# Two-layer mixer block: retention, local attention, gated recurrence, dense and expert feed-forward

A Trainium2 kernel in raw Bass, and a series of changes to it. Each change is traced through the code, then its result is given.

The kernel runs two layers over two row groups of 128, with hand-written semaphores between the engines. In each layer the tensor engine multiplies the normalised rows by 18 weight panels into PSUM banks 0 to 3, and the scalar engine evacuates them; panels 12 to 17 become the two halves of `gates` for three branches. Retention, windowed attention and a gated recurrence built by `products` over doubling block sizes give the branch outputs, which `project` multiplies by weights and `gated` sums into `merged`. Layer 0 ends in a dense feed-forward; layer 1 routes to 8 experts whose gated sums the vector engine accumulates in `ff_y`. The sync engine streams weights through three ring slots, and `link` and `own` make the vector engine wait for its own earlier writes.

## The inputs

The reference program's inputs, by name, type and shape:

~~~text
x_prompt: float32 [1, 128, 1024]
x_sample: float32 [1, 128, 1024]
c: float32 [1, 1024]
cache_na_k: float32 [1, 2, 128, 4, 128]
cache_na_v: float32 [1, 2, 128, 4, 128]
state_ret: float32 [1, 2, 2, 4, 128, 128]
state_hgrn: float32 [1, 2, 2, 4, 128, 128]
c_ctx: float32 [1024]
w_mod: float32 [2, 1024, 6144]
b_mod: float32 [2, 6144]
norm_g: float32 [2, 4, 1024]
w_in: float32 [2, 1024, 9216]
ret_decay: float32 [2, 2, 4]
na_rpb: float32 [2, 4, 15, 31]
hg_lb: float32 [2, 2, 512]
hg_norm: float32 [2, 512]
w_br: float32 [2, 3, 512, 1024]
w_o: float32 [2, 1024, 1024]
w_ffn_gu: float32 [1, 1024, 5632]
w_ffn_down: float32 [1, 2816, 1024]
w_router: float32 [1, 1024, 8]
w_exp_gu: float32 [1, 8, 1024, 5632]
w_exp_down: float32 [1, 8, 2816, 1024]
~~~

## The kernel

This version passes the check below. Parts that the changes do not touch are left out, as marked.

~~~python
from contextlib import ExitStack
import numpy as np
import concourse.bass as bass
from concourse import mybir
F32 = mybir.dt.float32
I32 = mybir.dt.int32
U32 = mybir.dt.uint32
ALU = mybir.AluOpType
ACT = mybir.ActivationFunctionType
AX_X = mybir.AxisListType.X
P = 128
D = 1024
KD = D // P
W = 512
H = 4
HD = W // H
L = 2
E = 8
FF = 2816
FS = 256
NFS = FF // FS
NMOD = 48
NWIN = 18
GRID_W, NA_COLS = 64, 16
EPS, F_MIN = 1e-6, 1e-30
SLOTS = 3
SLAB = KD * 2 * FS + 2 * D
NLEV = 7
CONST_W = {"ident": P, "cos": HD, "sin": HD, "above": P, "below": P, "mask_above": P, "mask_below": P,
           "ramp_up": P, "ramp_down": P, "window": P, "iota8": 8, "half": 2, "age": 2, "ones": 1}
CONST_AT = {}
# ... lines 32 to 35 left out
NCONST = _at
BR_AFTER = {13: 0, 15: 1, 17: 2}
STAGED = [0, 1, 4, 5, 7, 8, 9]
# ... lines 39 to 60 left out
def program(nc, x, c_t, b_mod_t, norm_t, lb_t, decay, hgn, rpb, cache_kt, cache_v, s_ret, s_hg, router, consts, levels,
# ... lines 62 to 64 left out
    with ExitStack() as ctx:
        def sb(name, width, dt=F32):
            return ctx.enter_context(nc.sbuf_tensor(name, [P, width], dt))[:, :]
        def sem(name):
            return ctx.enter_context(nc.semaphore(name))
# ... lines 70 to 96 left out
        pT1 = u2[:, 4 * D:5 * D].rearrange("p (s h t) -> p s h t", s=2, h=H)
        hq, f_pre, f_suf, k_f, k_b, f_sufx = (u1[:, i * D:(i + 1) * D] for i in range(6))
        b_prex, q_lev, k_lev = (u2[:, i * D:(i + 1) * D] for i in range(3))
        hatt = u2[:, 4 * D:5 * D]
        act_s = u1[:, 0:2 * W].rearrange("p (t c) -> p t c", t=2)[:, :, 0:FS]
        act_v = u1[:, D:2 * D].rearrange("p (b t c) -> p b t c", b=2, t=2)
        act_T = u1[:, 2 * D:3 * D].rearrange("p (b t j m) -> p b t j m", b=2, t=2, j=2)
        ff_y = u1[:, 3 * D:5 * D].rearrange("p (t c) -> p t c", t=2)
        brT = sb("brT", 2 * D).rearrange("p (b g k t) -> p b g k t", b=2, g=2, k=4)
        br = sb("br", 2 * D).rearrange("p (b g c) -> p b g c", b=2, g=2)
        state0 = sb("state0", 2 * W).rearrange("p (d h c) -> p d h c", d=2, h=H)
        ckT = sb("ckT", W).rearrange("p (h t) -> p h t", h=H)
        cv = sb("cv", W)
        state_out = sb("state_out", 2 * W)
        level_mask = sb("level_mask", 8 * P, I32).rearrange("p (v t) -> p v t", v=8)
        con = sb("con", NCONST)
        hgn_sb = sb("hgn_sb", W)
        rout_w = sb("rout_w", KD * E).rearrange("p (k e) -> p k e", k=KD)
        cond = sb("cond", KD * 2).rearrange("p (k g) -> p k g", k=KD)
        bm = sb("bm", L * NMOD).rearrange("p (l n) -> p l n", l=L)
        ng = sb("ng", L * 4 * KD).rearrange("p (l n k) -> p l n k", l=L, n=4)
        modc = sb("modc", NMOD * 2).rearrange("p (m k g) -> p m k g", m=6, k=KD)
        lbr = sb("lbr", L * 8).rearrange("p (l n) -> p l n", l=L)
        lbw = sb("lbw", 6 * 8).rearrange("p (n c) -> p n c", n=6)
        lb = sb("lb", L * 8).rearrange("p (l n) -> p l n", l=L)
        olb = sb("olb", L * 8).rearrange("p (l n) -> p l n", l=L)
        dec = sb("dec", L * 8)
# ... lines 124 to 134 left out
        negmax = sb("negmax", 8)
        psums = sb("psums", 8)
        pinv = sb("pinv", 8)
        rl = sb("rl", 2 * E).rearrange("p (g e) -> p g e", g=2)
        rmax = sb("rmax", 2 * 8).rearrange("p (g e) -> p g e", g=2)
        ridx = sb("ridx", 2 * 8, U32).rearrange("p (g e) -> p g e", g=2)
        rif = sb("rif", 2 * 8).rearrange("p (g e) -> p g e", g=2)
        rw = sb("rw", 2 * 8).rearrange("p (g e) -> p g e", g=2)
        rgate = sb("rgate", E * 2)
        r1 = sb("r1", 2 * E).rearrange("p (g e) -> p g e", g=2)
        ps = ctx.enter_context(nc.psum_tensor("ps", [P, 8, 512], F32))
        def con_(name):
            return con[:, CONST_AT[name]:CONST_AT[name] + CONST_W[name]]
        ident = con_("ident")
        s_const = sem("constants_loaded")
        s_x = sem("x_loaded")
        slab_in = [sem(f"slab_in{s}") for s in range(SLOTS)]
        s_bias = sem("bias_loaded")
        s_cache = sem("cache_loaded")
# ... lines 154 to 250 left out
        def released(key):
            kind, l, i = key
            return {"mod": (mod_done, 12 * l + i + 1), "win": (win_done, NWIN * l + i + 1),
                    "br": (pr_done, 6 * l + 2 * i + 2), "wo": (wo_done, 2 * l + i + 1),
                    "ffn": (down_done, i + 1)}[kind]
        @block.sync
        def _(sp):
            source = {"mod": w_mod, "win": w_in, "br": w_br, "wo": w_o, "ffn": w_ff}
            def load(key):
                s, _, before = plan[key]
                if before is not None:
                    sp.wait_ge(*released(before))
                src = source[key[0]][key[1], key[2]]
                sp.dma_start(ring[s][:, 0:src.shape[1]], src).then_inc(slab_in[s], 16)
            def load_expert(e, i):
                sp.dma_start(ring[i % SLOTS], w_ff[e + 1, i]).then_inc(slab_in[i % SLOTS], 16)
            for l in range(L):
                for i in range(SLOTS):
                    load(("mod", l, i))
                with sp.Fori(1, 12 // SLOTS) as t:
                    for s in range(SLOTS):
                        sp.wait_ge(mod_done, t * SLOTS + (12 * l + s - SLOTS + 1))
                        sp.dma_start(ring[s][:, 0:KD * 512], w_mod[l, t * SLOTS + s]).then_inc(slab_in[s], 16)
                for key in layer_slabs(l)[12:]:
                    if key[0] != "skip":
                        load(key)
                if l == 0:
                    for i in range(NFS):
                        load(("ffn", 0, i))
            for s in range(SLOTS):
                sp.wait_ge(*released(before0[s]))
                load_expert(0, s)
            def rest_of(e):
                for i in range(SLOTS, NFS):
                    sp.wait_ge(down_done, e * NFS + (NFS + i - SLOTS + 1))
                    load_expert(e, i)
            with sp.Fori(0, E - 1) as e:
                rest_of(e)
                for s in range(SLOTS):
                    sp.wait_ge(down_done, e * NFS + (NFS + max(i for i in range(NFS) if i % SLOTS == s) + 1))
                    load_expert(e + 1, s)
            rest_of(E - 1)
            for q in (s_kout, s_vout, s_srout, s_shout):
                sp.wait_ge(q, 16 * L)
            sp.wait_ge(s_yout, 16)
        @block.gpsimd
        def _(pool):
            for dst, src in ((con, consts), (cond, c_t), (bm, b_mod_t), (ng, norm_t), (lbr, lb_t), (dec, decay),
                             (rout_w, router), (level_mask, levels)):
                pool.dma_start(dst, src).then_inc(s_const, 16)
            pool.dma_start(x_sb, x).then_inc(s_x, 16)
            def power(out, in_, done, n):
                pool.tensor_tensor(out, in_, con_("half")[:, 0:1].broadcast_to([P, n]), ALU.pow).then_inc(done, 1)
            for l in range(L):
                if l:
                    pool.wait_ge(pr_read, 6 * l)
                pool.dma_start(bias, rpb[l]).then_inc(s_bias, 16)
                if l:
                    pool.wait_ge(pv_done, l)
                    pool.wait_ge(ho_done, l)
                pool.dma_start(ckT, cache_kt[l]).then_inc(s_cache, 16)
                pool.dma_start(cv, cache_v[l]).then_inc(s_cache, 16)
                pool.dma_start(state0, s_ret[l]).then_inc(s_sret, 16)
                if l:
                    pool.wait_ge(br_ready, 3 * l)
                pool.dma_start(hgn_sb, hgn[l]).then_inc(s_hgn, 16)
                if l == 0:
                    pool.wait_ge(s_const, 16 * 8)
                pool.wait_ge(ms_ready, 4 * l + 1)
                power(rs, ms, rs_ready, 2)
                pool.wait_ge(kd_ready, 1)
                pool.wait_ge(win_read, NWIN * l + 2)
                for d in range(2):
                    for h in range(H):
                        last = pool.tensor_scalar(kdec[:, d, h * HD:(h + 1) * HD], stage[:, 1, 0, h * HD:(h + 1) * HD],
                                                  kd[:, l, d, h:h + 1], None, ALU.mult)
                last.then_inc(kdec_ready, 1)
                pool.wait_ge(ve_ready, l + 1)
                power(hrs, hms, rsr_ready, 8)
                pool.wait_ge(win_read, NWIN * l + 6)
                pool.dma_start(new_k[l], stage[:, 1, 0, :]).then_inc(s_kout, 16)
                pool.wait_ge(win_read, NWIN * l + 7)
                pool.dma_start(new_v[l], nv[:, 0, :]).then_inc(s_vout, 16)
                pool.wait_ge(rst_read, l + 1)
                pool.dma_start(new_ret[l], state_out).then_inc(s_srout, 16)
                pool.wait_ge(ro_done, l + 1)
                pool.dma_start(state0, s_hg[l]).then_inc(s_shg, 16)
                pool.wait_ge(hms_ready, l + 1)
                power(hrs, hms, hrs_ready, 8)
                pool.wait_ge(hst_read, l + 1)
                pool.dma_start(new_hg[l], state_out).then_inc(s_shout, 16)
                for n in (1, 2, 3):
                    pool.wait_ge(ms_ready, 4 * l + n + 1)
                    power(rs, ms, rs_ready, 2)
            pool.wait_ge(x_new, 2 * L)
            pool.dma_start(y, x_sb).then_inc(s_yout, 16)
        @block.scalar
        def _(act):
            A = nc.scalar.activation
            chain = [0]
            def link(ins):
                chain[0] += 1
                ins.then_inc(act_step, 1)
                act.wait_ge(act_step, chain[0])
# ... lines 355 to 359 left out
            link(A(lgw[:, 0, :], lgw[:, 0, :], ACT.Exp, scale=-1.0))
            A(lgw[:, 0, :], lgw[:, 0, :], ACT.Ln, bias=con_("ones")).then_inc(declog_ready, 1)
            act.wait_ge(kdx_ready, 1)
            A(kd, kd, ACT.Exp).then_inc(kdexp_ready, 1)
# ... lines 364 to 371 left out
            def turn_read(l, n):
                w = 4 * l + 2 * (n == 2)
                for g in range(2):
# ... lines 375 to 379 left out
                    ins.then_inc(ht_act, 1)
            def post_norm(l, n, src):
                for g in range(2):
                    ins = A(xn[:, g, :], src[g], ACT.Square, accum_out=ss[:, g:g + 1])
                ins.then_inc(sq_ready, 1)
                act.wait_ge(rs_ready, 4 * l + n + 1)
                for g in range(2):
                    ins = A(xn[:, g, :], src[g], ACT.Copy, scale=rs[:, g:g + 1])
                ins.then_inc(post_read, 1)
            def softmax(l, lgt, off, done, ready):
# ... lines 390 to 396 left out
            def panel(l, j):
                act.wait_ge(win_done, NWIN * l + j + 1)
                func = ACT.Copy
                if j in STAGED:
# ... lines 401 to 408 left out
                    if j == 7:
                        func = ACT.Silu
                elif j in (2, 10):
                    dst = [rv_hi[:, g, :] for g in range(2)]
                elif j in (3, 11):
                    if j == 11:
                        act.wait_ge(br_ready, 3 * l + 1)
                    dst = [rg_hg[:, g, :] for g in range(2)]
                    func = ACT.Silu
                elif j == 6:
                    if l:
                        act.wait_ge(s_vout, 16 * l)
                    dst = [nv[:, g, :] for g in range(2)]
                else:
                    if j == 12:
                        act.wait_ge(na1_read, l + 1)
                    elif j > 13:
                        act.wait_ge(pr_read, 6 * l + j - 13)
                    o = 512 * (j % 2)
                    dst = [gates[:, g, o:o + 512] for g in range(2)]
                    func = ACT.Sigmoid
                for g in range(2):
                    ins = A(dst[g], ps[:, 2 * (j % 2) + g, :], func)
                ins.then_inc(win_read, 1)
            def ffn(tiles, base, first=0):
                for i in range(NFS + 1):
                    if i:
                        act.wait_ge(at_done, base + i)
                        A(act_T[:, (i - 1) % 2].rearrange("p t j m -> p t (j m)"), ps[:, 6:8, 0:FS], ACT.Copy)\
                            .then_inc(actT_ready, 1)
                    if i < NFS:
                        for t in range(tiles):
                            act.wait_ge(gu_done, 2 * base + 2 * i + t + 1)
                            if i:
                                act.wait_ge(act_ready, 2 * base + 2 * i + t - 1)
                            A(act_s[:, t, :], ps[:, 4 + t, 0:FS], ACT.Silu).then_inc(sil_ready, 1)
            for l in range(L):
                squares_x(l, 0)
                act.wait_ge(lg_ready, 1)
                if l:
                    act.wait_ge(pr_read, 6 * l)
                for d in range(2):
                    for h in range(H):
                        A(ratt[:, d, h, :], con_(("above", "below")[d]), ACT.Exp, scale=lg[:, l, d, h:h + 1])
                        ins = A(q_dec[:, d, h, :], con_(("ramp_up", "ramp_down")[d]), ACT.Exp,
                                scale=lg[:, l, d, h:h + 1])
                ins.then_inc(exps_ready, 1)
                act.wait_ge(mod_ready, l + 1)
                turn_read(l, 0)
                for j in range(NWIN):
# ... lines 459 to 467 left out
                        softmax(l, lg0, 0, max0_ready, p0_ready)
                    if j in (9, 10):
                        q = j - 4
                        act.wait_ge(t_done, 7 * l + q + 1)
                        dst = (f_pre, f_suf)[q - 5].rearrange("p (g c) -> p g c", g=2)
                        A(dst, ps[:, 6:8, :], ACT.Sigmoid).then_inc(t_read_act, 1)
                act.wait_ge(ho_done, l + 1)
                for g in range(2):
                    for h in range(H):
                        ins = A(f_pre[:, (4 * g + h) * HD:(4 * g + h + 1) * HD], ps[:, 6 + g, h * HD:(h + 1) * HD], ACT.Square,
                                accum_out=hss[:, 4 * g + h:4 * g + h + 1])
                ins.then_inc(hsq_ready, 1)
                act.wait_ge(ks_done, l + 1)
                A(q_lev.rearrange("p (b c) -> p b c", b=2), ps[:, 4:6, :], ACT.Copy).then_inc(ks_read, 1)
                act.wait_ge(hst_done, l + 1)
                act.wait_ge(s_srout, 16 * (l + 1))
                A(state_out.rearrange("p (b c) -> p b c", b=2), ps[:, 4:6, :], ACT.Copy).then_inc(hst_read, 1)
                act.wait_ge(wo_done, 2 * l + 2)
                post_norm(l, 1, [ps[:, 2 * g:2 * g + 2, :].rearrange("p b c -> p (b c)") for g in range(2)])
                squares_x(l, 2)
                turn_read(l, 2)
                if l == 0:
                    ffn(2, 0)
                    act.wait_ge(down_done, NFS)
                    post_norm(l, 3, [ps[:, 2 * g:2 * g + 2, :].rearrange("p b c -> p (b c)") for g in range(2)])
                else:
                    act.wait_ge(rdiff_ready, 1)
                    A(rw[:, :, 1:2], rw[:, :, 1:2], ACT.Exp).then_inc(rexp_ready, 1)
                    with act.Fori(0, E) as e:
                        ffn(2, e * NFS + NFS)
                    act.wait_ge(acc_read, E + 1)
                    post_norm(l, 3, [ff_y[:, g, :] for g in range(2)])
        @block.tensor
        def _(pe):
            mm = nc.tensor.matmul
            def slab(key, blocks):
                s, u, _ = plan[key]
                pe.wait_ge(slab_in[s], 16 * (u + 1))
                return ring[s][:, 0:KD * 512].rearrange("p (k c) -> p k c", k=blocks)
            def modulation(l):
# ... lines 508 to 511 left out
                with pe.Fori(0, 12 // SLOTS) as t:
                    for s in range(SLOTS):
                        pe.wait_ge(slab_in[s], t * 16 + 16 * (plan[("mod", l, s)][1] + 1))
                        w = ring[s][:, 0:KD * 512].rearrange("p (k c) -> p k c", k=KD)
                        for c in range(4):
                            out = ps[:, 0, bass.ds(t * (8 * SLOTS) + (8 * s + 2 * c), 2)]
                            for k in range(KD):
                                ins = mm(out, w[:, k, c * P:(c + 1) * P], cond[:, k, :], start=(k == 0), stop=(k == KD - 1))
                        ins.then_inc(mod_done, 1)
            def turn_rows(l, n):
# ... lines 522 to 527 left out
                    ins.then_inc(xt_done, 1)
            def panel(l, j):
                w = slab(("win", l, j), KD)
                if j == 0:
                    pe.wait_ge(ht_dve, 4 * l + 2)
                    pe.wait_ge(ht_act, 4 * l + 2)
                    pe.wait_ge(mod_ready, l + 1)
                elif j >= 2:
                    pe.wait_ge(win_read, NWIN * l + j - 1)
                if j >= 14:
                    pe.wait_ge(pr_read, 6 * l + j - 13)
                for g in range(2):
                    for k in range(KD):
                        ins = mm(ps[:, 2 * (j % 2) + g, :], hT[:, g, k, :], w[:, k, :], start=(k == 0), stop=(k == KD - 1))
                ins.then_inc(win_done, 1)
            def turn_panel(l, q):
                pe.wait_ge(win_read, NWIN * l + STAGED[q] + 1)
                if q < 2:
                    pe.wait_ge(rope_ready, 2 * l + q + 1)
                if 1 <= q <= 5:
                    pe.wait_ge(t_read_dve, 5 * l + q)
                elif q == 6:
                    pe.wait_ge(t_read_act, 2 * l + 1)
                for g in range(2):
                    src = rope[:, 0, :] if (q < 2 and g == 1) else stage[:, q % 2, g, :]
                    for h in range(H):
                        ins = nc.tensor.transpose(ps[:, 6 + g, h * P:(h + 1) * P], src[:, h * HD:(h + 1) * HD], ident)
                ins.then_inc(t_done, 1)
            def turn_heads(l, n, src, bank):
                pe.wait_ge(br_ready, 3 * l + n + 1)
                for g in range(2):
                    for h in range(H):
                        ins = nc.tensor.transpose(ps[:, bank + g, h * P:(h + 1) * P], src[:, g, h * HD:(h + 1) * HD], ident)
                ins.then_inc(brt_done, 1)
            def level(l, v):
# ... lines 563 to 568 left out
                for u in range(8):
                    ins = mm(ps[:, 6 + u // 4, (u % 4) * P:(u % 4 + 1) * P], k_lev[:, u * P:(u + 1) * P],
                             q[:, u * P:(u + 1) * P], start=True, stop=True)
                ins.then_inc(lev_done, 1)
            def project(l, n):
                w = slab(("br", l, n), 4)
                pe.wait_ge(brt_read, 3 * l + n + 1)
                pe.wait_ge(win_read, NWIN * l + 14 + 2 * n)
                for half in range(2):
                    for g in range(2):
                        for k in range(4):
                            ins = mm(ps[:, 2 * half + g, :], brT[:, n % 2, g, k, :], w[:, k, half * 512:(half + 1) * 512],
                                     start=(k == 0), stop=(k == 3))
                    ins.then_inc(pr_done, 1)
            def turn_merged(l):
                pe.wait_ge(merged_ready, l + 1)
                pe.wait_ge(hst_read, l + 1)
                for g in range(2):
                    for k in range(KD):
                        ins = nc.tensor.transpose(ps[:, 4 + 2 * g + k // 4, (k % 4) * P:(k % 4 + 1) * P],
                                                  merged[:, g, k * P:(k + 1) * P], ident)
                    ins.then_inc(mt_done, 1)
            def output(l):
                pe.wait_ge(mt_read, 2 * l + 2)
                pe.wait_ge(pr_read, 6 * l + 6)
                for half in range(2):
                    w = slab(("wo", l, half), KD)
                    for g in range(2):
                        for k in range(KD):
                            ins = mm(ps[:, 2 * g + half, :], hT[:, g, k, :], w[:, k, :], start=(k == 0), stop=(k == KD - 1))
                    ins.then_inc(wo_done, 1)
            def gate_rows(l, n, m):
                if n == 1:
                    pe.wait_ge(actT_ready, NFS if l == 0 else NFS * (E + 1))
                    pe.wait_ge(act_ready, 2 * (NFS if l == 0 else NFS * (E + 1)))
                for g in range(2):
                    for k in range(KD):
                        col = modc[:, m, k, g:g + 1].broadcast_to([P, P])
                        ins = mm(ps[:, 4 + 2 * g + k // 4, (k % 4) * P:(k % 4 + 1) * P], col, ident, start=True, stop=True)
                ins.then_inc(gb_done, 1)
            def ffn(tiles, base, slot_wait, acc_wait):
                for i in range(NFS + 1):
                    if i:
                        pe.wait_ge(act_ready, 2 * base + 2 * i)
                        for t in range(tiles):
                            for j in range(2):
                                ins = nc.tensor.transpose(ps[:, 6 + t, j * P:(j + 1) * P],
                                                          act_v[:, (i - 1) % 2, t, j * P:(j + 1) * P], ident)
                        ins.then_inc(at_done, 1)
                    if i < NFS:
                        slot_wait(i)
                        w = ring[i % SLOTS][:, 0:KD * 512].rearrange("p (k c) -> p k c", k=KD)
                        for t in range(tiles):
                            for k in range(KD):
                                ins = mm(ps[:, 4 + t, :], hT[:, t, k, :], w[:, k, :], start=(k == 0), stop=(k == KD - 1))
                            ins.then_inc(gu_done, 1)
                    if i:
                        w = ring[(i - 1) % SLOTS][:, KD * 512:SLAB].rearrange("p (k c) -> p k c", k=2)
                        pe.wait_ge(actT_ready, base + i)
                        if i == 1:
                            acc_wait()
                        for t in range(tiles):
                            for half in range(2):
                                for j in range(2):
                                    ins = mm(ps[:, 2 * t + half, :], act_T[:, (i - 1) % 2, t, j, :],
                                             w[:, j, half * 512:(half + 1) * 512],
                                             start=(i == 1 and j == 0), stop=(i == NFS and j == 1), skip_group_check=True)
                        ins.then_inc(down_done, 1)
# ... lines 637 to 717 left out
            def recurrence_out(l):
# ... lines 719 to 738 left out
                for d in range(2):
                    for h in range(H):
                        hc = slice(h * HD, (h + 1) * HD)
                        ins = mm(ps[:, 4 + d, hc], q_lev[:, d * W + h * HD:d * W + (h + 1) * HD], rv_hi[:, 0, hc],
                                 start=True, stop=True)
                ins.then_inc(hst_done, 1)
                turn_heads(l, 2, br[:, 0], 6)
            for l in range(L):
# ... lines 747 to 761 left out
                if l == 0:
                    ffn(2, 0, lambda i: slab(("ffn", 0, i), KD), lambda: pe.wait_ge(post_read, 1))
                else:
                    for g in range(2):
                        for k in range(KD):
                            ins = mm(ps[:, 0, g * E:(g + 1) * E], hT[:, g, k, :], rout_w[:, k, :], start=(k == 0), stop=(k == KD - 1))
                    ins.then_inc(rlog_done, 1)
                    pe.wait_ge(rcopy_ready, 1)
                    with pe.Fori(0, E) as e:
                        ffn(2, e * NFS + NFS,
                            lambda i: pe.wait_ge(slab_in[i % SLOTS], e * (16 * per_expert[i % SLOTS])
                                                 + 16 * (uses0[i % SLOTS] + i // SLOTS + 1)),
                            lambda: pe.wait_ge(acc_read, e + 1))
                gate_rows(l, 1, 5)
        @block.vector
        def _(dve):
            V = nc.vector
            chain = [0]
            def link(ins):
                chain[0] += 1
                ins.then_inc(dve_step, 1)
                dve.wait_ge(dve_step, chain[0])
            def own(ins, s, value):
                ins.then_inc(s, 1)
                dve.wait_ge(s, value)
# ... lines 787 to 790 left out
            dve.wait_ge(lbexp_ready, 1)
            link(V.tensor_tensor(lbw[:, 3, :], lbw[:, 1, :], lbw[:, 2, :], ALU.add))
            link(V.reciprocal(lbw[:, 4, :], lbw[:, 3, :]))
            link(V.tensor_tensor(lbw[:, 1:3, :], lbw[:, 1:3, :], lbw[:, 4, :].unsqueeze(1).broadcast_to([P, 2, 8]), ALU.mult))
            V.tensor_tensor(lb[:, 0, :], lbw[:, 1, :], lbw[:, 1, :], ALU.subtract)
            link(V.tensor_tensor(lbw[:, 5, :], lbw[:, 1, :], lbw[:, 2, :], ALU.add))
            link(V.tensor_tensor(lb[:, 1, :], lbw[:, 5, :], lbw[:, 1, :], ALU.subtract))
            V.tensor_scalar(olb, lb, -1.0, 1.0, ALU.mult, ALU.add)
            V.scalar_tensor_tensor(lgw[:, 0, :], dec, -1.0, dec, ALU.mult, ALU.max).then_inc(decabs_ready, 1)
            dve.wait_ge(declog_ready, 1)
            lgf = lg.rearrange("p l d h -> p (l d h)")
            own(V.scalar_tensor_tensor(lgf, dec, 0.0, lgw[:, 0, :], ALU.min, ALU.subtract), lg_ready, 1)
            for d in range(2):
                ins = V.tensor_scalar(kd[:, :, d, :], lg[:, :, d, :], con_("age")[:, d:d + 1], None, ALU.mult)
            ins.then_inc(kdx_ready, 1)
            dve.wait_ge(kdexp_ready, 1)
            V.tensor_scalar(kd, kd, HD ** -0.5, None, ALU.mult).then_inc(kd_ready, 1)
            def mean_square(l, n):
                dve.wait_ge(sq_ready, 4 * l + n + 1)
                V.tensor_scalar(ms, ss[:, 0:2], 1.0 / D, EPS, ALU.mult, ALU.add).then_inc(ms_ready, 1)
            def rows(l, n):
                dve.wait_ge(rs_ready, 4 * l + n + 1)
                for g in range(2):
                    V.tensor_scalar(xn[:, g, :], x_sb[:, g, :], rs[:, g:g + 1], None, ALU.mult).then_inc(xn_ready, 1)
# ... lines 815 to 835 left out
            def rotate(l, q):
# ... lines 837 to 849 left out
                link(ins)
                V.tensor_tensor(rope[:, 0, :], rope[:, 0, :], rope[:, 1, :], ALU.add).then_inc(rope_ready, 1)
            def turned(l, q, dst):
                dve.wait_ge(t_done, 7 * l + q + 1)
                V.tensor_copy(dst, ps[:, 6:8, :]).then_inc(t_read_dve, 1)
            def pair(v):
                return v.rearrange("p (b c) -> p b c", b=2)
            def retention(l):
# ... lines 858 to 870 left out
                link(ins)
                V.tensor_scalar(hms, mv[:, :, 1], 1e-5, None, ALU.add).then_inc(ve_ready, 1)
                dve.wait_ge(rsr_ready, l + 1)
                for u in range(8):
                    hc = slice((u % 4) * HD, (u % 4 + 1) * HD)
                    ins = V.tensor_scalar(br[:, 0, u // 4, hc], ps[:, 4 + u // 4, hc], mv[:, u, 0:1], hrs[:, u:u + 1],
                                          ALU.subtract, ALU.mult)
                own(ins, ro_read, l + 1)
                dve.wait_ge(win_read, NWIN * l + 4)
                V.tensor_tensor(br[:, 0], br[:, 0], rg_hg, ALU.mult).then_inc(br_ready, 1)
            def logits1(l):
                dve.wait_ge(na1_done, l + 1)
                V.scalar_tensor_tensor(lg1[:, :, 0, :], ps[:, 4, :].rearrange("p (h t) -> p h t", h=H), HD ** -0.5, bias,
                                       ALU.mult, ALU.add)
                own(V.tensor_scalar(lg1[:, :, 1, :], ps[:, 5, :].rearrange("p (h t) -> p h t", h=H), HD ** -0.5, None, ALU.mult),
                    na1_read, l + 1)
                link(V.tensor_reduce(negmax[:, 4:8], lg1.rearrange("p h s t -> p h (s t)"), AX_X, ALU.max))
                V.tensor_scalar(negmax[:, 4:8], negmax[:, 4:8], -1.0, None, ALU.mult).then_inc(max1_ready, 1)
            def logits0(l):
                dve.wait_ge(na0_done, l + 1)
                own(V.tensor_scalar(lg0, ps[:, 4, :].rearrange("p (h t) -> p h t", h=H), HD ** -0.5, None, ALU.mult),
                    na0_read, l + 1)
                link(V.tensor_reduce(negmax[:, 0:4], lg0, AX_X, ALU.max))
                V.tensor_scalar(negmax[:, 0:4], negmax[:, 0:4], -1.0, None, ALU.mult).then_inc(max0_ready, 1)
            def attention_out(l):
                dve.wait_ge(p1_ready, l + 1)
                dve.wait_ge(p0_ready, l + 1)
                link(V.reciprocal(pinv, psums))
                dve.wait_ge(pv_done, l + 1)
                for u in range(8):
                    hc = slice((u % 4) * HD, (u % 4 + 1) * HD)
                    ins = V.tensor_scalar(br[:, 1, u // 4, hc], ps[:, 4 + u // 4, hc], pinv[:, u:u + 1], None, ALU.mult)
                ins.then_inc(br_ready, 1)
            def forget(l, d, f, k):
                dve.wait_ge(t_read_act, 2 * l + d + 1)
                for h in range(H):
                    v = f.rearrange("p (g h t) -> p g h t", g=2, h=H)[:, :, h, :]
                    c = 4 * d + h
                    ins = V.tensor_scalar(v, v, olb[:, l, c:c + 1], lb[:, l, c:c + 1], ALU.mult, ALU.add)
                link(ins)
                link(V.tensor_scalar(f, f, F_MIN, None, ALU.max))
                link(V.tensor_scalar(k, f, -1.0, 1.0, ALU.mult, ALU.add))
            def halves(v, s):
                w = v.rearrange("p (b two s) -> p b two s", two=2, s=s)
                return w[:, :, 0, :], w[:, :, 1, :]
            def products(l, v):
                if v:
                    dve.wait_ge(lev_done, 8 * l + v)
                if v == NLEV:
                    V.tensor_tensor(k_lev, k_f, k_b, ALU.add).then_inc(lev_ready, 1)
                    return
                s = 1 << v
                (ql, qr), (kl, kr), (hl, hr) = halves(q_lev, s), halves(k_lev, s), halves(hq, s)
                V.tensor_tensor(qr, hr, halves(f_pre, s)[1], ALU.mult)
                V.tensor_tensor(ql, hl, halves(f_suf, s)[0], ALU.mult)
                V.tensor_tensor(kl, halves(k_f, s)[0], halves(f_sufx, s)[0], ALU.mult)
                V.tensor_tensor(kr, halves(k_b, s)[1], halves(b_prex, s)[1], ALU.mult).then_inc(lev_ready, 1)
                shape = [P, 2 * D // (4 * s), s]
                (pl, pr), (sl, sr) = halves(f_pre, s), halves(f_suf, s)
                xl, xr = halves(f_sufx, s)[0], halves(b_prex, s)[1]
                V.tensor_tensor(xl, xl, pr[:, :, s - 1:s].broadcast_to(shape), ALU.mult)
                link(V.tensor_tensor(xr, xr, sl[:, :, 0:1].broadcast_to(shape), ALU.mult))
                V.tensor_tensor(pr, pr, pl[:, :, s - 1:s].broadcast_to(shape), ALU.mult)
                link(V.tensor_tensor(sl, sl, sr[:, :, 0:1].broadcast_to(shape), ALU.mult))
            def level_read(l, v):
                dve.wait_ge(lev_done, 8 * l + v + 1)
                V.copy_predicated(hatt.rearrange("p (u t) -> p u t", u=8),
                                  level_mask[:, v, :].unsqueeze(1).broadcast_to([P, 8, P]),
                                  ps[:, 6:8, :].rearrange("p b (h t) -> p (b h) t", h=H)).then_inc(lev_read, 1)
            def heads_turned(l, n, bank):
                dve.wait_ge(brt_done, 3 * l + n + 1)
                V.tensor_copy(brT[:, n % 2].rearrange("p g k t -> p g (k t)"), ps[:, bank:bank + 2, :]).then_inc(brt_read, 1)
            def gated(l, n):
                if n:
                    dve.wait_ge(brt_done, 3 * l + 2)
                dve.wait_ge(win_read, NWIN * l + 14 + 2 * n)
                for half in range(2):
                    dve.wait_ge(pr_done, 6 * l + 2 * n + half + 1)
                    cols = slice(half * 512, (half + 1) * 512)
                    src = ps[:, 2 * half:2 * half + 2, :]
                    dst = merged[:, :, cols] if n == 0 else br[:, 1]
                    ins = V.tensor_tensor(dst, src, gates[:, :, cols], ALU.mult)
                    own(ins, pr_read, 6 * l + 2 * n + half + 1)
                    if n:
                        ins = V.tensor_tensor(merged[:, :, cols], merged[:, :, cols], br[:, 1], ALU.add)
                        if n == 2 and half == 1:
                            ins.then_inc(merged_ready, 1)
                        else:
                            link(ins)
            def recurrence_out(l):
                V.tensor_tensor(q_lev[:, 0:W], hq[:, W:2 * W], f_pre[:, W:2 * W], ALU.mult)
                V.tensor_tensor(q_lev[:, W:2 * W], hq[:, W:2 * W], f_suf[:, W:2 * W], ALU.mult)
                dve.wait_ge(lev_done, 8 * l + 8)
# ... lines 964 to 966 left out
                dve.wait_ge(s_hgn, 16 * (l + 1))
                V.tensor_tensor(rg_hg, rg_hg, hgn_sb.unsqueeze(1).broadcast_to([P, 2, W]), ALU.mult)
                dve.wait_ge(hsq_ready, l + 1)
                V.tensor_scalar(hms, hss, 1.0 / HD, EPS, ALU.mult, ALU.add).then_inc(hms_ready, 1)
                dve.wait_ge(hrs_ready, l + 1)
                for u in range(8):
# ... lines 973 to 976 left out
            def residual(l, n):
# ... lines 978 to 981 left out
                link(V.tensor_tensor(pair(wide).rearrange("p g (b c) -> p (g b) c", b=2),
                                     pair(wide).rearrange("p g (b c) -> p (g b) c", b=2), ps[:, 4:8, :], ALU.mult))
                own(V.tensor_tensor(x_sb, x_sb, xn, ALU.add), x_new, w)
            def ffn(tiles, base):
                for i in range(NFS):
                    for t in range(tiles):
                        dve.wait_ge(sil_ready, 2 * base + 2 * i + t + 1)
                        V.tensor_tensor(act_v[:, i % 2, t, :], act_s[:, t, :], ps[:, 4 + t, FS:2 * FS], ALU.mult)\
                            .then_inc(act_ready, 1)
            def routing():
                dve.wait_ge(rlog_done, 1)
                own(V.tensor_copy(rl.rearrange("p g e -> p (g e)"), ps[:, 0, 0:2 * E]), rcopy_ready, 1)
                for g in range(2):
                    link(V.max(rmax[:, g, :], rl[:, g, :]))
                for g in range(2):
                    ins = V.max_index(ridx[:, g, :], rmax[:, g, :], rl[:, g, :])
                V.tensor_tensor(rw[:, :, 1:2], rmax[:, :, 1:2], rmax[:, :, 0:1], ALU.subtract).then_inc(rdiff_ready, 1)
                dve.wait_ge(rexp_ready, 1)
                link(V.tensor_copy(rif, ridx))
                link(V.tensor_scalar(rw[:, :, 2:3], rw[:, :, 1:2], 1.0, None, ALU.add))
                link(V.reciprocal(rw[:, :, 3:4], rw[:, :, 2:3]))
                link(V.tensor_tensor(rw[:, :, 4:5], rw[:, :, 1:2], rw[:, :, 3:4], ALU.mult))
                rg = rgate.rearrange("p (e g) -> p g e", g=2)
                for g in range(2):
                    V.tensor_scalar(rg[:, g, :], con_("iota8"), rif[:, g, 0:1], rw[:, g, 3:4], ALU.is_equal, ALU.mult)
                    link(V.tensor_scalar(r1[:, g, :], con_("iota8"), rif[:, g, 1:2], rw[:, g, 4:5], ALU.is_equal, ALU.mult))
                link(V.tensor_tensor(rg, rg, r1, ALU.add))
            for l in range(L):
                mean_square(l, 0)
                dve.wait_ge(exps_ready, l + 1)
                for d, name in ((0, "mask_above"), (1, "mask_below")):
                    ins = V.tensor_tensor(ratt[:, d], ratt[:, d], con_(name).unsqueeze(1).broadcast_to([P, H, P]), ALU.mult)
                link(ins)
                V.tensor_tensor(decays, ratt[:, 0], ratt[:, 1], ALU.add)
                dve.wait_ge(s_bias, 16 * (l + 1))
                link(V.tensor_tensor(bias, bias, con_("window").unsqueeze(1).broadcast_to([P, H, P]), ALU.add))
                rows(l, 0)
                modulation(l)
# ... lines 1020 to 1029 left out
                turned(l, 4, pair(hq))
                logits0(l)
                V.memset(b_prex, 1.0)
                dve.wait_ge(pt1_done, l + 1)
                V.tensor_copy(pT1.rearrange("p s h t -> p s (h t)"), ps[:, 4:6, :]).then_inc(pt1_read, 1)
                forget(l, 0, f_pre, k_f)
                dve.wait_ge(pt0_done, l + 1)
                V.tensor_copy(pT0.rearrange("p h t -> p (h t)"), ps[:, 4, :]).then_inc(pt0_read, 1)
                forget(l, 1, f_suf, k_b)
                products(l, 0)
                attention_out(l)
                level_read(l, 0)
                products(l, 1)
                heads_turned(l, 0, 4)
                level_read(l, 1)
                products(l, 2)
                heads_turned(l, 1, 4)
                level_read(l, 2)
                products(l, 3)
# ... lines 1049 to 1065 left out
                        .then_inc(mt_read, 1)
                residual(l, 1)
                mean_square(l, 2)
                rows(l, 2)
                turn_read(l, 2)
                if l == 0:
                    ffn(2, 0)
                else:
                    routing()
                    own(V.memset(ff_y, 0.0), acc_read, 1)
                    with dve.Fori(0, E) as e:
                        ffn(2, e * NFS + NFS)
                        dve.wait_ge(down_done, e * NFS + 2 * NFS)
                        dve.wait_ge(acc_read, e + 1)
                        for t in range(2):
                            ins = V.scalar_tensor_tensor(ff_y[:, t].rearrange("p (b c) -> p b c", b=2), ps[:, 2 * t:2 * t + 2, :],
                                                         rgate[:, bass.ds(e * 2 + t, 1)],
                                                         ff_y[:, t].rearrange("p (b c) -> p b c", b=2), ALU.mult, ALU.add)
                        ins.then_inc(acc_read, 1)
                residual(l, 3)
def _layout(a):
    c = np.ascontiguousarray
    g = lambda n: np.asarray(a[n])
    rows = np.arange(P)
    def panels(w, width, blocks):
        lead = w.shape[:-2]
        n = w.shape[-1] // width
        v = w.reshape(lead + (blocks, P, n, width))
        k = len(lead)
        return v.transpose(tuple(range(k)) + (k + 2, k + 1, k, k + 3)).reshape(lead + (n, P, blocks * width))
# ... lines 1096 to 1100 left out
    out["lb_t"] = g("hg_lb").reshape(L, 2, H, HD).transpose(3, 0, 1, 2).reshape(P, L, 8)
    out["decay"] = np.broadcast_to(g("ret_decay").reshape(1, L * 8), (P, L * 8))
    out["hgn"] = np.broadcast_to(g("hg_norm")[:, None, :], (L, P, W))
    r, q = rows // GRID_W, rows % GRID_W
    row_off = r[None, :] - r[:, None] + 7
# ... lines 1106 to 1146 left out
_INS = ["x", "c_t", "b_mod_t", "norm_t", "lb_t", "decay", "hgn", "rpb", "cache_kt", "cache_v", "s_ret", "s_hg", "router",
        "consts", "levels", "w_mod", "w_in", "w_br", "w_o", "w_ff"]
_OUTS = [(P, 2 * D), (L, P, W), (L, P, W), (L, P, 2 * W), (L, P, 2 * W)]
def kernel(**inputs):
# ... lines 1151 to 1158 left out
    for name in _INS:
        a = laid[name]
        arrays[f"in_{name}"] = a
        args.append(nc.dram_tensor(f"in_{name}", a.shape, _mybir.dt.from_np(a.dtype), kind="ExternalInput").ap())
    for i, shape in enumerate(_OUTS):
        args.append(nc.dram_tensor(f"out_{i}", shape, _mybir.dt.float32, kind="ExternalOutput").ap())
# ... lines 1165 to 1173 left out
~~~

## The check

Each version is built for the chip and then run in the instruction-level simulator with its race detector on. The run must end, and the outputs must be finite and agree with the reference within bounds. A version can fail by a data race (a PSUM bank conflict among them), a semaphore race, a deadlock, NaN or inf, wrong values, a read of memory that it has not written, or a refusal by the build. The simulator fills memory that was never written with NaN and refuses most reads of bytes that still belong to an earlier tile.

## Change 1, to the kernel above

~~~diff
--- before.py
+++ after.py
@@ -422,8 +422,8 @@
                 else:
                     if j == 12:
                         act.wait_ge(na1_read, l + 1)
-                    elif j > 13:
-                        act.wait_ge(pr_read, 6 * l + j - 13)
+                    elif j % 2 == 0:
+                        act.wait_ge(pr_read, 6 * l + j - 12)
                     o = 512 * (j % 2)
                     dst = [gates[:, g, o:o + 512] for g in range(2)]
                     func = ACT.Sigmoid
@@ -495,7 +495,7 @@
                     A(rw[:, :, 1:2], rw[:, :, 1:2], ACT.Exp).then_inc(rexp_ready, 1)
                     with act.Fori(0, E) as e:
                         ffn(2, e * NFS + NFS)
-                    act.wait_ge(acc_read, E + 1)
+                    act.wait_ge(acc_read, E)
                     post_norm(l, 3, [ff_y[:, g, :] for g in range(2)])
         @block.tensor
         def _(pe):
@@ -771,7 +771,7 @@
                         ffn(2, e * NFS + NFS,
                             lambda i: pe.wait_ge(slab_in[i % SLOTS], e * (16 * per_expert[i % SLOTS])
                                                  + 16 * (uses0[i % SLOTS] + i // SLOTS + 1)),
-                            lambda: pe.wait_ge(acc_read, e + 1))
+                            lambda: pe.wait_ge(acc_read, e))
                 gate_rows(l, 1, 5)
         @block.vector
         def _(dve):
@@ -1072,11 +1072,11 @@
                     ffn(2, 0)
                 else:
                     routing()
-                    own(V.memset(ff_y, 0.0), acc_read, 1)
+                    link(V.memset(ff_y, 0.0))
                     with dve.Fori(0, E) as e:
                         ffn(2, e * NFS + NFS)
                         dve.wait_ge(down_done, e * NFS + 2 * NFS)
-                        dve.wait_ge(acc_read, e + 1)
+                        dve.wait_ge(acc_read, e)
                         for t in range(2):
                             ins = V.scalar_tensor_tensor(ff_y[:, t].rearrange("p (b c) -> p b c", b=2), ps[:, 2 * t:2 * t + 2, :],
                                                          rgate[:, bass.ds(e * 2 + t, 1)],
~~~

The change alters the `pr_read` waits of the scalar engine's gate panels, and takes the `ff_y` memset out of `acc_read`, lowering the three waits on that semaphore by one. Two things are to be checked: whether panels 14 to 17 write each half of `gates` only after `gated` has read it, and whether each lowered `acc_read` wait still covers the expert accumulation it guards.

Panels 12 to 17 write half `j % 2` of `gates`, and each multiply in `gated` that reads a half carries `own(ins, pr_read, 6 * l + 2 * n + half + 1)`. Panel 14 now awaits `6 * l + 2` and panel 16 awaits `6 * l + 4`; panels 15 and 17 follow them on the scalar engine's strict FIFO queue. Both halves of a branch are therefore read before either is rewritten. The higher counts are reachable, because `project` issues both halves with no wait between them and `gated` needs only `pr_done` for the second.

Only expert accumulations now raise `acc_read`, so it stands at e + 1 after expert e. The scalar engine's `E` = 8 needs all eight. The tensor and vector waits for `e` include expert e - 1.

At e = 0 the count is empty. `link(V.memset(ff_y, 0.0))` itself waits for the zeros, `rcopy_ready` shows the logits were read, and the `actT_ready` wait before `acc_wait()` depends on scalar copies queued behind `post_norm(l, 1, ...)`, which read banks 0 to 3. Each accumulation is covered.

Verdict: it passes the check.

Result: the version passed the check.

## Change 2, on top of change 1

~~~diff
--- before.py
+++ after.py
@@ -111,6 +111,7 @@
         level_mask = sb("level_mask", 8 * P, I32).rearrange("p (v t) -> p v t", v=8)
         con = sb("con", NCONST)
         hgn_sb = sb("hgn_sb", W)
+        junk = sb("junk", P)
         rout_w = sb("rout_w", KD * E).rearrange("p (k e) -> p k e", k=KD)
         cond = sb("cond", KD * 2).rearrange("p (k g) -> p k g", k=KD)
         bm = sb("bm", L * NMOD).rearrange("p (l n) -> p l n", l=L)
@@ -141,6 +142,7 @@
         rif = sb("rif", 2 * 8).rearrange("p (g e) -> p g e", g=2)
         rw = sb("rw", 2 * 8).rearrange("p (g e) -> p g e", g=2)
         rgate = sb("rgate", E * 2)
+        junk2 = sb("junk2", 1)
         r1 = sb("r1", 2 * E).rearrange("p (g e) -> p g e", g=2)
         ps = ctx.enter_context(nc.psum_tensor("ps", [P, 8, 512], F32))
         def con_(name):
@@ -474,7 +476,7 @@
                 act.wait_ge(ho_done, l + 1)
                 for g in range(2):
                     for h in range(H):
-                        ins = A(f_pre[:, (4 * g + h) * HD:(4 * g + h + 1) * HD], ps[:, 6 + g, h * HD:(h + 1) * HD], ACT.Square,
+                        ins = A(junk, ps[:, 6 + g, h * HD:(h + 1) * HD], ACT.Square,
                                 accum_out=hss[:, 4 * g + h:4 * g + h + 1])
                 ins.then_inc(hsq_ready, 1)
                 act.wait_ge(ks_done, l + 1)
@@ -534,8 +536,8 @@
                     pe.wait_ge(mod_ready, l + 1)
                 elif j >= 2:
                     pe.wait_ge(win_read, NWIN * l + j - 1)
-                if j >= 14:
-                    pe.wait_ge(pr_read, 6 * l + j - 13)
+                if j in (14, 16):
+                    pe.wait_ge(pr_read, 6 * l + j - 12)
                 for g in range(2):
                     for k in range(KD):
                         ins = mm(ps[:, 2 * (j % 2) + g, :], hT[:, g, k, :], w[:, k, :], start=(k == 0), stop=(k == KD - 1))
@@ -577,7 +579,7 @@
                 for half in range(2):
                     for g in range(2):
                         for k in range(4):
-                            ins = mm(ps[:, 2 * half + g, :], brT[:, n % 2, g, k, :], w[:, k, half * 512:(half + 1) * 512],
+                            ins = mm(ps[:, 2 * g + half, :], brT[:, n % 2, g, k, :], w[:, k, half * 512:(half + 1) * 512],
                                      start=(k == 0), stop=(k == 3))
                     ins.then_inc(pr_done, 1)
             def turn_merged(l):
@@ -909,7 +911,7 @@
                     ins = V.tensor_scalar(v, v, olb[:, l, c:c + 1], lb[:, l, c:c + 1], ALU.mult, ALU.add)
                 link(ins)
                 link(V.tensor_scalar(f, f, F_MIN, None, ALU.max))
-                link(V.tensor_scalar(k, f, -1.0, 1.0, ALU.mult, ALU.add))
+                V.tensor_scalar(k, f, -1.0, 1.0, ALU.mult, ALU.add)
             def halves(v, s):
                 w = v.rearrange("p (b two s) -> p b two s", two=2, s=s)
                 return w[:, :, 0, :], w[:, :, 1, :]
@@ -929,7 +931,7 @@
                 (pl, pr), (sl, sr) = halves(f_pre, s), halves(f_suf, s)
                 xl, xr = halves(f_sufx, s)[0], halves(b_prex, s)[1]
                 V.tensor_tensor(xl, xl, pr[:, :, s - 1:s].broadcast_to(shape), ALU.mult)
-                link(V.tensor_tensor(xr, xr, sl[:, :, 0:1].broadcast_to(shape), ALU.mult))
+                V.tensor_tensor(xr, xr, sl[:, :, 0:1].broadcast_to(shape), ALU.mult)
                 V.tensor_tensor(pr, pr, pl[:, :, s - 1:s].broadcast_to(shape), ALU.mult)
                 link(V.tensor_tensor(sl, sl, sr[:, :, 0:1].broadcast_to(shape), ALU.mult))
             def level_read(l, v):
@@ -947,7 +949,7 @@
                 for half in range(2):
                     dve.wait_ge(pr_done, 6 * l + 2 * n + half + 1)
                     cols = slice(half * 512, (half + 1) * 512)
-                    src = ps[:, 2 * half:2 * half + 2, :]
+                    src = ps[:, 0:4, :].rearrange("p (g b) c -> p b g c", b=2)[:, half]
                     dst = merged[:, :, cols] if n == 0 else br[:, 1]
                     ins = V.tensor_tensor(dst, src, gates[:, :, cols], ALU.mult)
                     own(ins, pr_read, 6 * l + 2 * n + half + 1)
@@ -1036,6 +1038,7 @@
                 dve.wait_ge(pt0_done, l + 1)
                 V.tensor_copy(pT0.rearrange("p h t -> p (h t)"), ps[:, 4, :]).then_inc(pt0_read, 1)
                 forget(l, 1, f_suf, k_b)
+                link(V.tensor_copy(junk2, con_("half")[:, 0:1]))
                 products(l, 0)
                 attention_out(l)
                 level_read(l, 0)
~~~

The change sends the squares to `junk`, regroups the banks of `project`, drops links in `forget` and `products`, and adds a linked copy into `junk2`. Two things are to be checked: whether `pr` and `sl` in `products` are overwritten only after the `xl` and `xr` multiplies have read them, and whether the eight squares may write the same `junk` columns without a wait between them.

In `products` the four updates run in the order `xl`, `xr`, `pr`, `sl`, and only the last is linked. `xl` multiplies by `pr[:, :, s - 1:s]`. At `v = 0`, `s` is 1, so that read and the later write of `pr` walk the same elements in the same order. At `v = 1`, `s` is 2: `xl` takes the second element of each of 256 pairs for both positions, while the third multiply rewrites both elements. No wait stands between the issue of `xl` and that of the `pr` multiply, so the write to `f_pre`, part of `u1`, is unordered after the read. That is a data race; `xr` and `sl` share the gap.

The eight squares write the same 128 columns of `junk` with no wait between them, a second fault. It is met later: on the scalar queue the squares stand behind panel 14, whose `pr_read` wait needs `gated(l, 0)`, hence `project(l, 0)` and its `brt_read` from `heads_turned(l, 0, 4)`, which the vector engine issues after `products(l, 1)`.

Verdict: it fails with a data race.

Result: the version failed with a data race.

~~~text
RaceCondition: Single-core race (core 0)
WRITE(u1) without proper synchronization with prior op READ(u1) which is DVE instruction #123, but this WRITE is only synchronized with DVE instructions through #109.
Prior Instruction I-3998 : DVE TensorTensor out=[dt.float32@u1_set+5120:[[6144, 128], [4, 256], [1, 2]]] in=[dt.float32@u1_set+5120:[[6144, 128], [4, 256], [1, 2]], dt.float32@u1_set+1027:[[6144, 128], [4, 256], [0, 2]]] op=AluOpType.mult 
Current Instruction I-4000 : DVE TensorTensor out=[dt.float32@u1_set+1026:[[6144, 128], [4, 256], [1, 2]]] in=[dt.float32@u1_set+1026:[[6144, 128], [4, 256], [1, 2]], dt.float32@u1_set+1025:[[6144, 128], [4, 256], [0, 2]]] op=AluOpType.mult 
~~~

## Change 3, on top of change 1

~~~diff
--- before.py
+++ after.py
@@ -111,6 +111,7 @@
         level_mask = sb("level_mask", 8 * P, I32).rearrange("p (v t) -> p v t", v=8)
         con = sb("con", NCONST)
         hgn_sb = sb("hgn_sb", W)
+        junk = sb("junk", P)
         rout_w = sb("rout_w", KD * E).rearrange("p (k e) -> p k e", k=KD)
         cond = sb("cond", KD * 2).rearrange("p (k g) -> p k g", k=KD)
         bm = sb("bm", L * NMOD).rearrange("p (l n) -> p l n", l=L)
@@ -422,8 +423,8 @@
                 else:
                     if j == 12:
                         act.wait_ge(na1_read, l + 1)
-                    elif j % 2 == 0:
-                        act.wait_ge(pr_read, 6 * l + j - 12)
+                    elif j > 13:
+                        act.wait_ge(pr_read, 6 * l + j - 13)
                     o = 512 * (j % 2)
                     dst = [gates[:, g, o:o + 512] for g in range(2)]
                     func = ACT.Sigmoid
@@ -474,7 +475,7 @@
                 act.wait_ge(ho_done, l + 1)
                 for g in range(2):
                     for h in range(H):
-                        ins = A(f_pre[:, (4 * g + h) * HD:(4 * g + h + 1) * HD], ps[:, 6 + g, h * HD:(h + 1) * HD], ACT.Square,
+                        ins = A(junk, ps[:, 6 + g, h * HD:(h + 1) * HD], ACT.Square,
                                 accum_out=hss[:, 4 * g + h:4 * g + h + 1])
                 ins.then_inc(hsq_ready, 1)
                 act.wait_ge(ks_done, l + 1)
~~~

The change makes every gate panel above 13 on the scalar engine wait for `pr_read` at `j - 13`, and sends the eight squares' elementwise output to a new buffer `junk`. Two things are to be checked: whether consecutive squares may write the same `junk` columns with no wait between them, and whether each half of `gates` is rewritten only after `gated` has read it.

The loop over `g` and `h` issues eight squares, each with `junk`, all 128 columns, as its elementwise output. The scalar engine waits for `ho_done` before the first, and `hsq_ready` is attached to the last; no line between them waits. The Trainium skill's page "ScalarE: Activation LUTs" states that back-to-back ACTIVATEs overlap, so issue order does not place one write's end before the next write's start. The version it starts from gave each square its own columns at `(4 * g + h) * HD`. Here the second square writes `junk` while the first square's write is not known to be complete, which is a write-after-write data race. Each square still has its own column of `hss`, so a chip's sums would not be harmed; the detector's rule is what breaks.

Panels 14 to 17 await `pr_read` at `6 * l + 1` to `6 * l + 4`. Panel 14 rewrites half 0 after branch 0's half 0 is read, panel 15 half 1 after half 1, and panels 16 and 17 do the same for branch 1. That place holds.

Verdict: it fails with a data race.

Result: the version failed with a data race.

~~~text
RaceCondition: Single-core race (core 0)
WRITE(junk) without proper synchronization with prior op WRITE(junk) which is Activation instruction #79, but this WRITE is only synchronized with Activation instructions through #74.
Prior Instruction I-602 : ACT Activation wait:S[ho_done]>=1 out=[dt.float32@junk_set:[[128, 128], [1, 128]], dt.float32@hss_set:[[8, 128], [1, 1]]] in=[dt.float32@ps_set+3072:[[4096, 128], [1, 128]], 0, 1, 0] func=ActivationFunctionType.Square 
Current Instruction I-603 : ACT Activation out=[dt.float32@junk_set:[[128, 128], [1, 128]], dt.float32@hss_set+1:[[8, 128], [1, 1]]] in=[dt.float32@ps_set+3200:[[4096, 128], [1, 128]], 0, 1, 0] func=ActivationFunctionType.Square 
~~~

## Change 4, on top of change 1

~~~diff
--- before.py
+++ after.py
@@ -534,8 +534,8 @@
                     pe.wait_ge(mod_ready, l + 1)
                 elif j >= 2:
                     pe.wait_ge(win_read, NWIN * l + j - 1)
-                if j >= 14:
-                    pe.wait_ge(pr_read, 6 * l + j - 13)
+                if j in (14, 16):
+                    pe.wait_ge(pr_read, 6 * l + j - 12)
                 for g in range(2):
                     for k in range(KD):
                         ins = mm(ps[:, 2 * (j % 2) + g, :], hT[:, g, k, :], w[:, k, :], start=(k == 0), stop=(k == KD - 1))
@@ -577,7 +577,7 @@
                 for half in range(2):
                     for g in range(2):
                         for k in range(4):
-                            ins = mm(ps[:, 2 * half + g, :], brT[:, n % 2, g, k, :], w[:, k, half * 512:(half + 1) * 512],
+                            ins = mm(ps[:, 2 * g + half, :], brT[:, n % 2, g, k, :], w[:, k, half * 512:(half + 1) * 512],
                                      start=(k == 0), stop=(k == 3))
                     ins.then_inc(pr_done, 1)
             def turn_merged(l):
@@ -947,7 +947,7 @@
                 for half in range(2):
                     dve.wait_ge(pr_done, 6 * l + 2 * n + half + 1)
                     cols = slice(half * 512, (half + 1) * 512)
-                    src = ps[:, 2 * half:2 * half + 2, :]
+                    src = ps[:, 0:4, :].rearrange("p (g b) c -> p b g c", b=2)[:, half]
                     dst = merged[:, :, cols] if n == 0 else br[:, 1]
                     ins = V.tensor_tensor(dst, src, gates[:, :, cols], ALU.mult)
                     own(ins, pr_read, 6 * l + 2 * n + half + 1)
~~~

The change makes `project` write bank `2 * g + half`, has `gated` read through a matching view, and, among the tensor engine's panels, leaves a `pr_read` wait only before the matmuls of panels 14 and 16. Two things are to be checked: whether panels 14 to 17 overwrite banks 0 to 3 only after `gated` has read them, and whether `src` selects the banks that `project` wrote for that `half`.

Panel `j` writes banks `2 * (j % 2) + g`: panels 14 and 16 take banks 0 and 1, panels 15 and 17 take 2 and 3. `project` now puts half 0 in banks 0 and 2 and half 1 in banks 1 and 3, so panel 14 overwrites one bank of each half. Its wait is `6 * l + 2`, raised when `gated(l, 0)` has read both halves; panel 16 awaits `6 * l + 4`, both halves of branch 1. Panels 15 and 17 follow on the same engine, where matmuls start and complete in program order. The counts are reachable, since `project` has no wait between its halves and `gated` needs only `pr_done` for the second.

`src` splits four banks as `(g b)` with `b=2`, so bank 2g + b goes to index (b, g), and `[:, half]` leaves banks `2 * g + half` in order of `g`. Half 0 reads banks 0 and 2, exactly those whose last matmul raised `pr_done`. Meanwhile half 1 fills banks 1 and 3, so no bank is read and written at once.

Verdict: it passes the check.

Result: the version passed the check.

## Change 5, on top of change 4

~~~diff
--- before.py
+++ after.py
@@ -422,8 +422,8 @@
                 else:
                     if j == 12:
                         act.wait_ge(na1_read, l + 1)
-                    elif j % 2 == 0:
-                        act.wait_ge(pr_read, 6 * l + j - 12)
+                    elif j > 13:
+                        act.wait_ge(pr_read, 6 * l + j - 13)
                     o = 512 * (j % 2)
                     dst = [gates[:, g, o:o + 512] for g in range(2)]
                     func = ACT.Sigmoid
@@ -577,7 +577,7 @@
                 for half in range(2):
                     for g in range(2):
                         for k in range(4):
-                            ins = mm(ps[:, 2 * g + half, :], brT[:, n % 2, g, k, :], w[:, k, half * 512:(half + 1) * 512],
+                            ins = mm(ps[:, 2 * half + g, :], brT[:, n % 2, g, k, :], w[:, k, half * 512:(half + 1) * 512],
                                      start=(k == 0), stop=(k == 3))
                     ins.then_inc(pr_done, 1)
             def turn_merged(l):
@@ -947,7 +947,7 @@
                 for half in range(2):
                     dve.wait_ge(pr_done, 6 * l + 2 * n + half + 1)
                     cols = slice(half * 512, (half + 1) * 512)
-                    src = ps[:, 0:4, :].rearrange("p (g b) c -> p b g c", b=2)[:, half]
+                    src = ps[:, 2 * half:2 * half + 2, :]
                     dst = merged[:, :, cols] if n == 0 else br[:, 1]
                     ins = V.tensor_tensor(dst, src, gates[:, :, cols], ALU.mult)
                     own(ins, pr_read, 6 * l + 2 * n + half + 1)
~~~

The change returns `project` and `gated` to banks `2 * half + g`, and has every scalar-engine gate panel above 13 wait for `pr_read` at `j - 13`. Two things are to be checked: whether panels 14 to 17 rewrite a half of `gates` only after `gated` has read it, and whether the tensor engine's waits at panels 14 and 16 protect the banks `project` now fills.

Panel 14 awaits `pr_read` at `6 * l + 1`, panel 15 at `6 * l + 2`, panel 16 at `6 * l + 3` and panel 17 at `6 * l + 4`. In `gated`, the multiply for branch `n` and `half` reads that half of `gates` and raises the count to `6 * l + 2 * n + half + 1`. Panels 14 and 15 rewrite halves 0 and 1 of branch 0, whose reads give counts `6 * l + 1` and `6 * l + 2`; panels 16 and 17 rewrite those of branch 1, counts `6 * l + 3` and `6 * l + 4`. Every rewrite has its own read behind it. Panels 12 and 13 of layer 1 come after `act.wait_ge(pr_read, 6 * l)`.

`project` fills bank `2 * half + g`, so half 0 is banks 0 and 1, and `src` takes `ps[:, 2 * half:2 * half + 2, :]`, the same pair. On the tensor engine, panel 14 writes banks 0 and 1 and panel 15 banks 2 and 3. Panel 14's wait is `6 * l + 2`, both halves read, and panel 15 follows in matmul program order. Panel 16's `6 * l + 4` covers panels 16 and 17 likewise.

Verdict: it passes the check.

Result: the version passed the check.

## Change 6, on top of change 4

~~~diff
--- before.py
+++ after.py
@@ -111,6 +111,7 @@
         level_mask = sb("level_mask", 8 * P, I32).rearrange("p (v t) -> p v t", v=8)
         con = sb("con", NCONST)
         hgn_sb = sb("hgn_sb", W)
+        junk = sb("junk", P)
         rout_w = sb("rout_w", KD * E).rearrange("p (k e) -> p k e", k=KD)
         cond = sb("cond", KD * 2).rearrange("p (k g) -> p k g", k=KD)
         bm = sb("bm", L * NMOD).rearrange("p (l n) -> p l n", l=L)
@@ -141,6 +142,7 @@
         rif = sb("rif", 2 * 8).rearrange("p (g e) -> p g e", g=2)
         rw = sb("rw", 2 * 8).rearrange("p (g e) -> p g e", g=2)
         rgate = sb("rgate", E * 2)
+        junk2 = sb("junk2", 1)
         r1 = sb("r1", 2 * E).rearrange("p (g e) -> p g e", g=2)
         ps = ctx.enter_context(nc.psum_tensor("ps", [P, 8, 512], F32))
         def con_(name):
@@ -474,7 +476,7 @@
                 act.wait_ge(ho_done, l + 1)
                 for g in range(2):
                     for h in range(H):
-                        ins = A(f_pre[:, (4 * g + h) * HD:(4 * g + h + 1) * HD], ps[:, 6 + g, h * HD:(h + 1) * HD], ACT.Square,
+                        ins = A(junk, ps[:, 6 + g, h * HD:(h + 1) * HD], ACT.Square,
                                 accum_out=hss[:, 4 * g + h:4 * g + h + 1])
                 ins.then_inc(hsq_ready, 1)
                 act.wait_ge(ks_done, l + 1)
@@ -1036,6 +1038,7 @@
                 dve.wait_ge(pt0_done, l + 1)
                 V.tensor_copy(pT0.rearrange("p h t -> p (h t)"), ps[:, 4, :]).then_inc(pt0_read, 1)
                 forget(l, 1, f_suf, k_b)
+                link(V.tensor_copy(junk2, con_("half")[:, 0:1]))
                 products(l, 0)
                 attention_out(l)
                 level_read(l, 0)
~~~

The change sends the elementwise output of the eight squares to `junk` instead of `f_pre`, and adds a linked copy into `junk2` before `products(l, 0)`. Two things are to be checked: whether the added link keeps the `dve_step` count and its wait in agreement, and whether the eight squares may write the same columns of `junk` with no wait between them.

`link` adds one to `chain[0]`, attaches one increment of `dve_step` to the instruction and waits for the new total. The added copy stands in the unrolled Python loop over `l`, outside any `Fori`, so one count, one increment and one wait are added together per layer, and the count and the wait of every later `link` move up together. Count and wait agree, and layer 1's copy into `junk2` comes after layer 0's was awaited.

The squares run twice over `g` and four times over `h`, and all eight write the full 128 columns of `junk`. The wait for `ho_done` precedes the first, and the single `hsq_ready` increment rides on the eighth. Back-to-back activations overlap on the scalar engine, so being next in its FIFO does not mean the earlier write has finished. The second square therefore writes `junk` with nothing ordering it after the first square's write: a write-after-write data race. The sums go to eight separate columns of `hss`, so a chip would still deliver them; what is broken is the detector's rule on `junk`.

Verdict: it fails with a data race.

Result: the version failed with a data race.

~~~text
RaceCondition: Single-core race (core 0)
WRITE(junk) without proper synchronization with prior op WRITE(junk) which is Activation instruction #79, but this WRITE is only synchronized with Activation instructions through #74.
Prior Instruction I-600 : ACT Activation wait:S[ho_done]>=1 out=[dt.float32@junk_set:[[128, 128], [1, 128]], dt.float32@hss_set:[[8, 128], [1, 1]]] in=[dt.float32@ps_set+3072:[[4096, 128], [1, 128]], 0, 1, 0] func=ActivationFunctionType.Square 
Current Instruction I-601 : ACT Activation out=[dt.float32@junk_set:[[128, 128], [1, 128]], dt.float32@hss_set+1:[[8, 128], [1, 1]]] in=[dt.float32@ps_set+3200:[[4096, 128], [1, 128]], 0, 1, 0] func=ActivationFunctionType.Square 
~~~
